# A change to a kernel

A Trainium2 kernel in Tile for eight cores. Each change is traced through the code before it is run; then its result is given, and at the end why.

## The inputs

From the reference program:

~~~python
D_MODEL = 1024
BATCH = 1
SEQ = 256
DEPTH = 2
GRID_W = 64
CTX_LEN = 256
N_MIXERS = 3
N_MOD = 6
EPS = 1e-6
S5_GROUP = 16
S5_GROUPS = D_MODEL // S5_GROUP
S5_STATE = 64
N_DIRS = 2
DT_MIN = 1e-3
DT_MAX = 1e-1
POOL_WINDOWS = (2, 4, 8, 16)
POOL_GROUPS = len(POOL_WINDOWS)
POOL_WIDTH = D_MODEL // POOL_GROUPS
FNET_GROUPS = 4
FNET_WIDTH = D_MODEL // FNET_GROUPS
D_FF = 2816
N_EXPERTS = 8
TOP_K = 2
D_FF_EXPERT = 3584
N_S5_LAYERS = (DEPTH - 1) // N_MIXERS + 1
N_POOL_LAYERS = (DEPTH - 2) // N_MIXERS + 1
N_FNET_LAYERS = (DEPTH - 3) // N_MIXERS + 1
N_DENSE_LAYERS = (DEPTH + 1) // 2
N_MOE_LAYERS = DEPTH // 2
kernel_name = "hybrid_s5_pool_fourier_moe_dit"
~~~

The reference program's inputs, by name, type and shape, before any split over the cores:

~~~text
x: bfloat16 [1, 256, 1024]
c: bfloat16 [1, 1024]
ctx: bfloat16 [1, 256, 1024]
c_ctx: bfloat16 [1024]
ada_w: bfloat16 [2, 1024, 6144]
ada_b: bfloat16 [2, 6144]
norm_mix: bfloat16 [2, 1024]
norm_ffn: bfloat16 [2, 1024]
norm_final: bfloat16 [1024]
s5_lambda_re: bfloat16 [1, 2, 64, 64]
s5_lambda_im: bfloat16 [1, 2, 64, 64]
s5_log_step: bfloat16 [1, 2, 64]
s5_b_re: bfloat16 [1, 2, 64, 64, 16]
s5_b_im: bfloat16 [1, 2, 64, 64, 16]
s5_c_re: bfloat16 [1, 2, 64, 16, 64]
s5_c_im: bfloat16 [1, 2, 64, 16, 64]
s5_d: bfloat16 [1, 1024]
s5_glu_w: bfloat16 [1, 1024, 1024]
s5_glu_b: bfloat16 [1, 1024]
pool_w: bfloat16 [1, 4, 256, 256]
pool_b: bfloat16 [1, 1024]
pool_scale: bfloat16 [1, 1024]
fnet_w: bfloat16 [0, 1024, 1024]
fnet_b: bfloat16 [0, 1024]
ffn_w_gate: bfloat16 [1, 1024, 2816]
ffn_w_up: bfloat16 [1, 1024, 2816]
ffn_w_down: bfloat16 [1, 2816, 1024]
moe_router: bfloat16 [1, 1024, 8]
moe_w_gate: bfloat16 [1, 8, 1024, 3584]
moe_w_up: bfloat16 [1, 8, 1024, 3584]
moe_w_down: bfloat16 [1, 8, 3584, 1024]
~~~

## The kernel

This version passes the check below. Parts that the changes do not touch are left out, as marked.

~~~python
import numpy as np
import ml_dtypes
import concourse.bass as bass
from concourse import mybir
DBG = None
BF = mybir.dt.bfloat16
F32 = mybir.dt.float32
ALU = mybir.AluOpType
# ... lines 9 to 15 stand in the diff
        "s5_lambda_re": g + (None,),
        "s5_lambda_im": g + (None,),
        "s5_log_step": g,
        "s5_b_re": g + (None, None),
        "s5_b_im": g + (None, None),
# ... lines 21 to 32 left out
def _consts():
    kk = np.concatenate([np.arange(9), [0.5], 8.0 * np.arange(64)]).astype(np.float32)
# ... lines 35 to 37 left out
    ident = np.eye(128)
    sel = np.zeros((128, 2, 64))
# ... lines 40 to 55 left out
    ones = np.ones((128, 128))
    bf = np.concatenate([ident, sel.reshape(128, 128)] + pools + [tri, ones], axis=1).astype(ml_dtypes.bfloat16)
    return np.ascontiguousarray(f32), np.ascontiguousarray(bf)
def kernel(tc, ins, outs):
    nc = tc.nc
    V, A, PL, T, SP = nc.vector, nc.scalar, nc.gpsimd, nc.tensor, nc.sync
    out = outs[0]
    dep = mybir.DependencyInfo(mybir.DependencyClass.Sync, mybir.DependencyReason.DATA)
    def after(i, m):
        tc.add_manual_dep(i.ins, m.ins.name, dep, reason="pace")
        return i
    def dump(name, ap):
        if DBG is None:
            return
        t = nc.dram_tensor("dbg_" + name, list(ap.shape), ap.dtype, kind="Internal")
        DBG[name] = "dbg_" + name
        SP.dma_start(out=t[:] if len(ap.shape) == 1 else t[:], in_=ap)
    pid_sp = SP.partition_id()
    pid_v = V.partition_id()
    cf_np, cb_np = _consts()
    cf_d = nc.inline_tensor(cf_np, name="cst_f32")
    cb_d = nc.inline_tensor(cb_np, name="cst_bf16")
# ... lines 78 to 84 left out
    ):
        def psa(shape=(128, 512), dt=F32):
            return PSA.tile(list(shape), dt, name="pa", tag="pa")
        def psb(shape=(128, 1024), dt=F32):
            return PSB.tile(list(shape), dt, name="pb", tag="pb")
        cur = {"A": 57344, "B": 114688, "G": 43008}
        def ralloc(reg, shape, dt, name):
            n = int(np.prod(shape[1:])) * (4 if dt == F32 else 2)
            t = R.tile(list(shape), dt, name=name, tag=name, offset=cur[reg])
            cur[reg] += (n + 31) // 32 * 32
            lim = {"A": 114688, "B": 172032, "G": 57344}[reg]
            assert cur[reg] <= lim, (name, cur[reg])
            return t
        def ct(shape, dt, name, off):
            return C.tile(list(shape), dt, name=name, tag=name, offset=off)
        def pt(shape, dt, name):
            return P.tile(list(shape), dt, name=name, tag=name)
# ... lines 102 to 104 left out
        cf = pt([128, 330], F32, "cf")
        cb = pt([128, 1024], BF, "cb")
        kk = cf[:, 0:74]
        iota = cf[:, 74:330]
        ident = cb[:, 0:128]
        sel = cb[:, 128:256].rearrange("p (s c) -> p s c", s=2)
        poolm = cb[:, 256:768].rearrange("p (w c) -> p w c", w=4)
# ... lines 112 to 129 stand in the diff
        SP.dma_start(out=wm[:, :, 1, :], in_=awv[0][:, :, bass.ds(pid_sp * 128 + 1024, 128)])
        rowt = pt([1, 3, 128], BF, "rowt")
# ... lines 132 to 167 stand in the diff
        V.scalar_tensor_tensor(sc2[:], sct[:], 1.0, ccol[:], ALU.add, ALU.mult)
        scb = pt([128, 8], BF, "scb")
        V.tensor_scalar(scb[:], sc2[:, 1, :], 0.5, None, ALU.mult)
        slhs = ralloc("G", [128, 8, 2, 64], BF, "slhs")
        for j in range(2):
            V.tensor_scalar(slhs[:, :, j, :], sc2[:, j, :].unsqueeze(2).to_broadcast([128, 8, 64]), 0.5, None, ALU.mult)
        lstb = ralloc("G", [8, 128], BF, "lstb")
# ... lines 175 to 182 left out
        lre, lim, dcol = lt[:, 0:8], lt[:, 8:16], lt[:, 24:32]
# ... lines 184 to 190 left out
        a_, yb = small(), small()
        V.tensor_tensor(a_, lre, step, ALU.mult)
        V.scalar_tensor_tensor(yb, lim, 1.0 / (2 * np.pi), step, ALU.mult, ALU.mult)
        th = small()
        A.activation(th, a_, ACTF.Tanh, scale=0.5)
        E = ralloc("G", [128, 8, 9], F32, "E")
        V.tensor_tensor(E[:], a_.unsqueeze(2).to_broadcast([128, 8, 9]), kk[:, 0:9].unsqueeze(1).to_broadcast([128, 8, 9]), ALU.mult)
        A.activation(E[:], E[:], ACTF.Exp)
        em1, t0 = small(), small()
# ... lines 200 to 224 stand in the diff
        V.scalar_tensor_tensor(nr, t1, -2.0, nr, ALU.mult, ALU.add)
        ni = PW[:, 1, :, 1]
        V.tensor_tensor(l2, lre, lre, ALU.mult)
        V.tensor_tensor(t1, lim, lim, ALU.mult)
        V.tensor_tensor(l2, l2, t1, ALU.add)
# ... lines 230 to 238 left out
        Bb = ralloc("G", [128, 2, 8, 16], BF, "Bb")
# ... lines 240 to 247 left out
        Bpad = ralloc("B", [128, 2, 8, 240], BF, "Bpad")
        PL.memset(Bpad[:], 0.0)
        PL.tensor_copy(Bpad[:, :, :, 112:128].rearrange("p a g h -> p (a g) h"), Bb[:].rearrange("p a g h -> p (a g) h"))
        Px = ralloc("A", [128, 2, 8, 9, 16], BF, "Px")
        A.activation(Px[:, 0].rearrange("p g k h -> p (g k) h"), PW[:, 0].rearrange("p g k -> p (g k)").unsqueeze(2).to_broadcast([128, 72, 16]), ACTF.Copy)
        A.activation(Px[:, 1].rearrange("p g k h -> p (g k) h"), PW[:, 1].rearrange("p g k -> p (g k)").unsqueeze(2).to_broadcast([128, 72, 16]), ACTF.Copy)
        m1 = ralloc("A", [128, 8, 9, 16], BF, "m1")
        m2 = ralloc("A", [128, 8, 9, 16], BF, "m2")
        Bp = ralloc("A", [128, 2, 8, 8, 16], BF, "Bp")
        def bx(t, n):
            return t.unsqueeze(2).to_broadcast([128, 8, n, 16])
        for i in range(2):
            V.tensor_tensor(m1[:, :, 0:8], Px[:, 0, :, 0:8], bx(Bb[:, i], 8), ALU.mult)
            V.tensor_tensor(m2[:, :, 0:8], Px[:, 1, :, 0:8], bx(Bb[:, 1 - i], 8), ALU.mult)
# ... lines 262 to 306 stand in the diff
            if s % 2 == 0:
                A.activation(sqs[:, 0, :], X[:, s, :], ACTF.Square, accum_out=ss0[:, s : s + 1])
            else:
                V.scalar_tensor_tensor(sqs[:, 1, :], X[:, s, :], 1.0, X[:, s, :], ALU.mult, ALU.mult, accum_out=ss0[:, s : s + 1])
        def rsq(dst, src, n, shape):
            V.tensor_scalar(dst, src, 1.0 / n, EPS, ALU.mult, ALU.add)
            PL.tensor_tensor(dst, dst, mhalf[:].to_broadcast(shape), ALU.pow)
# ... lines 314 to 326 left out
        for s in range(4):
            V.scalar_tensor_tensor(u[:, :, s, :], X[:, s, bass.ds(pid_v * 128, 128)].rearrange("p (g h) -> p g h", g=8), inv0[:, s : s + 1], modc[:, 1].rearrange("p (g h) -> p g h", g=8), ALU.mult, ALU.mult)
        V.tensor_tensor(u[:], u[:], modc[:, 2].rearrange("p (g h) -> p g h", g=8).unsqueeze(2).to_broadcast([128, 8, 4, 16]), ALU.add)
        xo = ralloc("G", [128, 4, 128], BF, "xo")
        V.tensor_copy(xo[:], X[:, :, bass.ds(pid_v * 128, 128)])
        xT = ct([128, 64, 4], F32, "xT", 7680)
        px = psa((128, 4, 64), BF)
# ... lines 334 to 339 stand in the diff
        V.tensor_copy(vc[:], pv[:])
        pa_ = psa((128, 12))
        for l in range(2):
            for t in range(6):
                for k in range(8):
# ... lines 345 to 350 stand in the diff
                inc = cc.remote_dma_broadcast_einops(dst, src, remote_sem=cc.sems[i], **kw)
                return cc.wait_inc(cc.sems[i], inc, acquire=[dst])
            ag(adag[:], adao[:], 0, "R p f -> S p R f")
            ada = pt([128, 2, 48], F32, "ada")
            for l in range(2):
                V.tensor_copy(ada[:, l].rearrange("p (r t) -> p r t", r=8), adag[:, :, 6 * l : 6 * l + 6])
# ... lines 357 to 367 left out
            wcols = pt([128, 3, 8], F32, "wcols")
            V.scalar_tensor_tensor(wcols[:, 0], ada[:, 0, 32:40], 1.0, vc[:, 8:16], ALU.add, ALU.mult)
            V.scalar_tensor_tensor(wcols[:, 1], ada[:, 1, 8:16], 1.0, vc[:, 0:8], ALU.add, ALU.mult)
            V.scalar_tensor_tensor(wcols[:, 2], ada[:, 1, 32:40], 1.0, vc[:, 16:24], ALU.add, ALU.mult)
            shb = pt([128, 2, 8], BF, "shb")
            V.tensor_copy(shb[:, 0], ada[:, 0, 24:32])
            V.tensor_copy(shb[:, 1], ada[:, 1, 24:32])
# ... lines 375 to 435 stand in the diff
            gt = ct([128, 256], BF, "gt", 16896)
            A.activation(gt[:], pg[:], ACTF.Tanh, bias=glubh[:], scale=0.5)
            gq = ct([128, 256], F32, "gq", 15872)
            V.scalar_tensor_tensor(gq[:], gt[:], 1.0, z[:].rearrange("p c t -> p (c t)"), ALU.add, ALU.mult)
            h1 = ct([128, 256], F32, "h1", 8704)
            V.scalar_tensor_tensor(h1[:], gq[:], gm0h[:], xT[:].rearrange("p c s -> p (c s)"), ALU.mult, ALU.add)
            h1b = ct([128, 256], BF, "h1b", 9728)
            V.tensor_copy(h1b[:], h1[:])
# ... lines 444 to 456 stand in the diff
            V.memset(bcol[:], 0.0)
            for i, wt in enumerate((wfg, wfu)):
                for f, (o, n) in enumerate(FT):
                    for k in range(8):
                        T.matmul(pbias[0:n, 3 * i + f : 3 * i + f + 1], wt[:, k, o : o + n], shb[:, 0, k : k + 1], start=(k == 0), stop=(k == 7))
            for f, (o, n) in enumerate(FT):
# ... lines 463 to 471 stand in the diff
            INV = ct([128, 256], F32, "INV", 14848)
            act = ct([128, 3, 256], BF, "act", 4096)
            ps_g = []
            for f, (o, n) in enumerate(FT):
                p2 = psa((128, 2, 256))
                for i, wt in enumerate((wfg, wfu)):
# ... lines 478 to 486 stand in the diff
                g1 = C.tile([128, 256], F32, name="g1_%d" % f, tag="g1_%d" % f, offset=5632)
                s1 = C.tile([128, 256], BF, name="s1_%d" % f, tag="s1_%d" % f, offset=6656)
                g2 = C.tile([128, 256], F32, name="g2_%d" % f, tag="g2_%d" % f, offset=7168)
                V.tensor_tensor(g1[0:n], p2[0:n, 0, :], INV[0:n], ALU.mult)
                A.activation(s1[0:n], g1[0:n], ACTF.Silu, bias=bcol[0:n, f : f + 1])
                V.tensor_tensor(g2[0:n], p2[0:n, 1, :], INV[0:n], ALU.mult)
                V.scalar_tensor_tensor(act[0:n, f], g2[0:n], bcol[0:n, 3 + f : 4 + f], s1[0:n], ALU.add, ALU.mult)
            ffo = ct([128, 8, 256], BF, "ffo", 10752)
            for m in range(4):
                p2 = psa((128, 2, 256))
# ... lines 497 to 507 left out
            for tt in range(2):
                ts_ = slice(128 * tt, 128 * tt + 128)
                T.matmul(ph2[:, tt], h1b[:, ts_], ident, start=True, stop=False)
                T.matmul(ph2[:, tt], h1l[:, ts_], ident, start=False, stop=False)
                for r in range(8):
                    T.matmul(ph2[:, tt], par[:, r, ts_], dg0[:], start=False, stop=(r == 7))
            h2o = ct([128, 2, 128], BF, "h2o", 5632)
# ... lines 515 to 521 stand in the diff
                for h in range(2):
                    pr_ = psa((128, 512))
                    for q in range(4):
                        k = 4 * h + q
                        gpt = P.tile([128, 128], BF, name="gpt", tag="gpt%d" % (k % 2))
                        V.tensor_scalar(gpt[:], ones, gp[:, v, k : k + 1], None, ALU.mult)
# ... lines 528 to 543 left out
            def inv_of(src, name, scr):
                ss = pt([128, 2], F32, "ss" + name)
                A.activation(scr[:, 0:1024], src[:, 0, :], ACTF.Square, accum_out=ss[:, 0:1])
                V.scalar_tensor_tensor(scr[:, 1024:2048], src[:, 1, :], 1.0, src[:, 1, :], ALU.mult, ALU.mult, accum_out=ss[:, 1:2])
                iv = pt([128, 2], F32, "iv" + name)
# ... lines 549 to 555 stand in the diff
            for tt in range(2):
                V.tensor_scalar(hn[:, tt], h2[:, tt], iv2[:, tt : tt + 1], None, ALU.mult)
            plt_ = ct([128, 8, 256], BF, "plt", 4096)
            for q in range(4):
                pp = psa((128, 2, 256))
# ... lines 561 to 567 left out
            h3 = ct([128, 2, 1024], BF, "h3", 15872)
# ... lines 569 to 595 left out
            selb = pt([128, 2], BF, "selb")
# ... lines 597 to 603 left out
            A.activation(rt[:, 2], rt[:, 1], ACTF.Tanh)
            V.tensor_scalar(rt[:, 2], rt[:, 2], 0.5, 0.5, ALU.mult, ALU.add)
            V.tensor_tensor(rt[:, 2], rt[:, 2], rt[:, 0], ALU.mult)
            V.tensor_tensor(rt[:, 3], rt[:, 0], iv3[:], ALU.mult)
            ppos = psa((128, 2))
            T.matmul(ppos[:, 0:1], tri, selb[:, 0:1], start=True, stop=True)
# ... lines 610 to 615 stand in the diff
                V.tensor_scalar(Pi[:, tt], iota, rt[:, 4, tt : tt + 1], rt[:, 3, tt : tt + 1], ALU.is_equal, ALU.mult)
# ... lines 617 to 684 stand in the diff
                    A.activation(mo[:, 2 * m : 2 * m + 2], p2[:], ACTF.Copy)
            dump("mo", mo[:])
            mp = RB0[:].rearrange("p (r t) -> p r t", r=8)
            ag(mp, mo[:], 5, "R p S f -> S p R f", rearr=True)
            ph4 = psa((128, 2, 128))
            for tt in range(2):
# ... lines 691 to 697 stand in the diff
            SP.dma_start(out=nf[:], in_=ins["norm_final"][:].partition_broadcast(128))
            scr4 = R.tile([128, 2048], BF, name="scr4", tag="scr4", offset=8192)
            iv4 = inv_of(h4, "4", scr4)
            for tt in range(2):
                o = R.tile([128, 1024], BF, name="o%d" % tt, tag="o%d" % tt, offset=16384 + 2048 * tt)
                V.scalar_tensor_tensor(o[:], h4[:, tt], iv4[:, tt : tt + 1], nf[:], ALU.mult, ALU.mult)
                SP.dma_start(out=out[0, 128 * tt : 128 * tt + 128, :], in_=o[:])
~~~

## The check

Each version is built for the chip and then run in the instruction-level simulator with its race detector on. The run must end, and the outputs must be finite and agree with the reference within bounds. A version can fail by a data race, a semaphore race, a deadlock, NaN or inf, wrong values, a read of memory that it has not written, or a refusal by the build. The simulator fills memory that was never written with NaN and refuses most reads of bytes that still belong to an earlier tile. Tile gives a tile its slot at its first write; tiles of one tag take their slots in the order in which the code first writes them, while other ready work may be reordered; a deadlock over slots is found when the kernel is built.

## Change 1, to the kernel above

~~~diff
--- before.py
+++ after.py
@@ -9,7 +9,6 @@
 ACTF = mybir.ActivationFunctionType
 S3 = ("core_a", "core_b", "hbm")
 EPS = 1e-6
-CAP = 128
 def input_shard_spec():
     g = (None, None, S3)
     return {
@@ -112,18 +111,25 @@
         tri = cb[:, 768:896]
         ones = cb[:, 896:1024]
         ccol = pt([128, 2, 8], BF, "ccol")
-        SP.dma_start(out=ccol[:, 0, :], in_=ins["c_ctx"][:].rearrange("(p k) -> p k", k=8))
-        SP.dma_start(out=ccol[:, 1, :], in_=ins["c"][0].rearrange("(p k) -> p k", k=8))
         lam = ralloc("G", [8, 2, 128], BF, "lam")
         lst = pt([8, 2], BF, "lst")
+        SP.dma_start(out=lst[:], in_=ins["s5_log_step"][0].rearrange("d g -> g d"))
         SP.dma_start(out=lam[:, 0, :].rearrange("g (d p) -> g d p", d=2), in_=ins["s5_lambda_re"][0].rearrange("d g p -> g d p"))
         SP.dma_start(out=lam[:, 1, :].rearrange("g (d p) -> g d p", d=2), in_=ins["s5_lambda_im"][0].rearrange("d g p -> g d p"))
-        SP.dma_start(out=lst[:], in_=ins["s5_log_step"][0].rearrange("d g -> g d"))
-        SP.dma_start(out=cb[:], in_=cb_d[:])
-        SP.dma_start(out=cf[:], in_=cf_d[:])
+        A.dma_start(out=cb[:, 0:128], in_=cb_d[:, 0:128])
+        A.dma_start(out=cf[:, 0:74], in_=cf_d[:, 0:74])
+        dsb = pt([8, 16], BF, "dsb")
+        SP.dma_start(out=dsb[:], in_=ins["s5_d"][0].rearrange("(g h) -> g h", g=8))
+        A.dma_start(out=ccol[:, 0, :], in_=ins["c_ctx"][:].rearrange("(p k) -> p k", k=8))
+        A.dma_start(out=ccol[:, 1, :], in_=ins["c"][0].rearrange("(p k) -> p k", k=8))
         X = ralloc("B", [128, 4, 1024], BF, "X")
         SP.dma_start(out=X[0:64], in_=ins["ctx"][0].rearrange("(p s) n -> p s n", s=4))
         SP.dma_start(out=X[64:128], in_=ins["x"][0].rearrange("(p s) n -> p s n", s=4))
+        Bsb = ralloc("G", [128, 2, 8, 16], BF, "Bsb")
+        Csb = ralloc("G", [128, 2, 128], BF, "Csb")
+        for d in range(2):
+            for i, n in enumerate(("s5_b_re", "s5_b_im")):
+                SP.dma_start(out=Bsb[64 * d : 64 * d + 64, i], in_=ins[n][0, d].rearrange("g p h -> p g h"))
         wm = ralloc("A", [128, 8, 2, 128], BF, "wm")
         awv = [ins["ada_w"][l].rearrange("(p k) n -> p k n", k=8) for l in range(2)]
         SP.dma_start(out=wm[:, :, 0, :], in_=awv[0][:, :, bass.ds(pid_sp * 128, 128)])
@@ -132,36 +138,61 @@
         SP.dma_start(out=rowt[:, 0, :], in_=ins["ada_b"][0:1, bass.ds(pid_sp * 128, 128)])
         SP.dma_start(out=rowt[:, 1, :], in_=ins["ada_b"][0:1, bass.ds(pid_sp * 128 + 1024, 128)])
         SP.dma_start(out=rowt[:, 2, :], in_=ins["norm_mix"][0:1, bass.ds(pid_sp * 128, 128)])
-        Bsb = ralloc("G", [128, 2, 8, 16], BF, "Bsb")
-        Csb = ralloc("G", [128, 2, 128], BF, "Csb")
-        for d in range(2):
-            for i, n in enumerate(("s5_b_re", "s5_b_im")):
-                SP.dma_start(out=Bsb[64 * d : 64 * d + 64, i], in_=ins[n][0, d].rearrange("g p h -> p g h"))
         for i, n in enumerate(("s5_c_re", "s5_c_im")):
             for d in range(2):
                 SP.dma_start(out=Csb[:, i, 64 * d : 64 * d + 64], in_=ins[n][0, d].rearrange("g h p -> (g h) p"))
-        dsb = pt([8, 16], BF, "dsb")
-        SP.dma_start(out=dsb[:], in_=ins["s5_d"][0].rearrange("(g h) -> g h", g=8))
+        A.dma_start(out=cb[:, 128:1024], in_=cb_d[:, 128:1024])
+        awb = ralloc("A", [128, 2, 8, 768], BF, "awb")
+        for l in range(2):
+            for h in range(2):
+                SP.dma_start(out=awb[:, l, 4 * h : 4 * h + 4], in_=awv[l][:, 4 * h : 4 * h + 4, bass.ds(pid_sp * 768, 768)])
         vr = ralloc("G", [53, 128], BF, "vr")
+        for l in range(2):
+            SP.dma_start(out=vr[41 + 6 * l : 47 + 6 * l], in_=ins["ada_b"][l, bass.ds(pid_sp * 768, 768)].rearrange("(t p) -> t p", p=128))
         SP.dma_start(out=vr[0:8], in_=ins["norm_mix"][1].rearrange("(k p) -> k p", p=128))
         SP.dma_start(out=vr[8:24], in_=ins["norm_ffn"][:].rearrange("l (k p) -> (l k) p", p=128))
         SP.dma_start(out=vr[24:32], in_=ins["pool_b"][0].rearrange("(k p) -> k p", p=128))
         SP.dma_start(out=vr[32:40], in_=ins["pool_scale"][0].rearrange("(k p) -> k p", p=128))
         SP.dma_start(out=vr[40:41], in_=ins["s5_glu_b"][:])
-        for l in range(2):
-            SP.dma_start(out=vr[41 + 6 * l : 47 + 6 * l], in_=ins["ada_b"][l, bass.ds(pid_sp * 768, 768)].rearrange("(t p) -> t p", p=128))
-        awb = ralloc("A", [128, 2, 8, 768], BF, "awb")
-        for l in range(2):
-            for h in range(2):
-                SP.dma_start(out=awb[:, l, 4 * h : 4 * h + 4], in_=awv[l][:, 4 * h : 4 * h + 4, bass.ds(pid_sp * 768, 768)])
         gluw = ct([128, 8, 128], BF, "gluw", 5632)
         SP.dma_start(out=gluw[:], in_=ins["s5_glu_w"][0].rearrange("(k p) n -> p k n", p=128))
+        wfg = ralloc("B", [128, 8, 352], BF, "wfg")
+        wfu = ralloc("B", [128, 8, 352], BF, "wfu")
+        wfd = ralloc("B", [128, 3, 1024], BF, "wfd")
+        SP.dma_start(out=wfg[:], in_=ins["ffn_w_gate"][0].rearrange("(k p) n -> p k n", p=128))
+        SP.dma_start(out=wfu[:], in_=ins["ffn_w_up"][0].rearrange("(k p) n -> p k n", p=128))
+        SP.dma_start(out=wfd[:, 0:2], in_=ins["ffn_w_down"][0, 0:256].rearrange("(k p) n -> p k n", p=128))
+        SP.dma_start(out=wfd[0:96, 2], in_=ins["ffn_w_down"][0, 256:352])
         poolw = pt([128, 8, 256], BF, "poolw")
         SP.dma_start(out=poolw[:], in_=ins["pool_w"][0].rearrange("g (k p) n -> p (g k) n", p=128))
         r9f = pt([128, 8, 9], BF, "r9f")
         SP.dma_start(out=r9f[:, :, 0:8], in_=ins["moe_router"][0].rearrange("(k p) e -> p k e", p=128))
+        SP.dma_start(out=cf[:, 74:330], in_=cf_d[:, 74:330])
+        gsrc = ins["moe_w_gate"][0, 0].rearrange("(k p) n -> p k n", p=128)
+        usrc = ins["moe_w_up"][0, 0].rearrange("(k p) n -> p k n", p=128)
+        dsrc = ins["moe_w_down"][0, 0].rearrange("(f p) n -> p f n", p=128)
+        wg, wu, wd = [None] * 4, [None] * 4, [None] * 4
+        def load_gu(i, up, m=None):
+            wl, src, base, nm = (wu, usrc, 57344, "wu%d") if up else (wg, gsrc, 0, "wg%d")
+            t = R.tile([128, 8, 896], BF, name=nm % i, tag=nm % i, offset=base + 14336 * i)
+            for h in range(2):
+                d_ = SP.dma_start(out=t[:, 4 * h : 4 * h + 4], in_=src[:, 4 * h : 4 * h + 4, 896 * i : 896 * i + 896])
+                if m is not None:
+                    after(d_, m)
+            wl[i] = t
+        def load_d(i, m=None):
+            t = R.tile([128, 7, 1024], BF, name="wd%d" % i, tag="wd%d" % i, offset=114688 + 14336 * i)
+            for a_, b_ in ((0, 4), (4, 7)):
+                d_ = SP.dma_start(out=t[:, a_:b_], in_=dsrc[:, 7 * i + a_ : 7 * i + b_, :])
+                if m is not None:
+                    after(d_, m)
+            wd[i] = t
+        load_gu(0, False)
+        load_gu(1, False)
         mhalf = pt([128, 1], F32, "mhalf")
         V.memset(mhalf[:], -0.5)
+        onef = pt([128, 128], F32, "onef")
+        V.memset(onef[:], 1.0)
         sct = pt([128, 2, 8], F32, "sct")
         A.activation(sct[:], ccol[:], ACTF.Tanh, scale=0.5)
         sc2 = pt([128, 2, 8], F32, "sc2")
@@ -200,25 +231,24 @@
         V.tensor_scalar(t0, th, -1.0, 1.0, ALU.mult, ALU.add)
         V.reciprocal(t0, t0)
         V.scalar_tensor_tensor(em1, th, 2.0, t0, ALU.mult, ALU.mult)
-        ph = ralloc("A", [128, 2, 8, 74], F32, "ph")
-        pr = ralloc("A", [128, 2, 8, 74], F32, "pr")
-        V.tensor_tensor(ph[:, 0], yb.unsqueeze(2).to_broadcast([128, 8, 74]), kk.unsqueeze(1).to_broadcast([128, 8, 74]), ALU.mult)
-        V.tensor_scalar(ph[:, 1], ph[:, 0], 0.25, None, ALU.add)
         MG = 12582912.0
-        V.tensor_scalar(pr[:], ph[:], MG, -MG, ALU.add, ALU.add)
-        V.tensor_tensor(ph[:], ph[:], pr[:], ALU.subtract)
         TPI = 6.283185
+        ph = ralloc("A", [128, 2, 8, 64], F32, "ph")
+        pr = ralloc("A", [128, 2, 8, 64], F32, "pr")
+        phs = ralloc("G", [128, 2, 8, 10], F32, "phs")
+        prs = ralloc("G", [128, 2, 8, 10], F32, "prs")
+        def phase(E_, ph_, pr_, k0, k1):
+            n = k1 - k0
+            E_.tensor_tensor(ph_[:, 0], yb.unsqueeze(2).to_broadcast([128, 8, n]), kk[:, k0:k1].unsqueeze(1).to_broadcast([128, 8, n]), ALU.mult)
+            E_.tensor_scalar(ph_[:, 1], ph_[:, 0], 0.25, None, ALU.add)
+            E_.tensor_scalar(pr_[:], ph_[:], MG, -MG, ALU.add, ALU.add)
+            E_.tensor_tensor(ph_[:], ph_[:], pr_[:], ALU.subtract)
+        phase(V, phs, prs, 0, 10)
         tr = ralloc("G", [128, 2, 8, 10], F32, "tr")
-        A.activation(tr[:].rearrange("p a g k -> p (a g) k"), ph[:, :, :, 0:10].rearrange("p a g k -> p (a g) k"), ACTF.Sin, scale=TPI)
-        rot = ct([128, 2, 8, 64], BF, "rot", 0)
-        A.activation(rot[:].rearrange("p a g k -> p (a g) k"), ph[:, :, :, 10:74].rearrange("p a g k -> p (a g) k"), ACTF.Sin, scale=TPI)
-        rs_, rc_ = rot[:, 0], rot[:, 1]
+        A.activation(tr[:].rearrange("p a g k -> p (a g k)"), phs[:].rearrange("p a g k -> p (a g k)"), ACTF.Sin, scale=TPI)
         PW = ralloc("G", [128, 2, 8, 9], F32, "PW")
         V.tensor_tensor(PW[:, 0], E[:], tr[:, 1, :, 0:9], ALU.mult)
         V.tensor_tensor(PW[:, 1], E[:], tr[:, 0, :, 0:9], ALU.mult)
-        Asc = ct([128, 8, 64], F32, "Asc", 2048)
-        PL.tensor_copy(Asc[:], E[:, :, 8:9].to_broadcast([128, 8, 64]))
-        PL.memset(Asc[:, :, 0:1], 0.0)
         nr, t1, t2, l2, kr, ki = small(), small(), small(), small(), small(), small()
         V.tensor_tensor(nr, em1, tr[:, 1, :, 1], ALU.mult)
         V.tensor_tensor(t1, tr[:, 0, :, 9], tr[:, 0, :, 9], ALU.mult)
@@ -262,45 +292,13 @@
             op = ALU.subtract if i == 0 else ALU.add
             V.tensor_tensor(Bp[0:64, i, :, ::-1, :], m1[0:64, :, 0:8], m2[0:64, :, 0:8], op)
             V.tensor_tensor(Bp[64:128, i], m1[64:128, :, 0:8], m2[64:128, :, 0:8], op)
-        Ct = ralloc("G", [128, 2, 8, 16], BF, "Ct")
-        pc = psa((128, 256), BF)
-        for i in range(2):
-            T.transpose(pc[:, 128 * i : 128 * i + 128], Csb[:, i, :], ident)
-        V.tensor_copy(Ct[:].rearrange("p a g h -> p (a g h)"), pc[:])
-        CC = ralloc("B", [128, 2, 8, 17, 16], BF, "CC")
-        PL.memset(CC[0:64, :, :, 0:8, :], 0.0)
-        PL.memset(CC[64:128, :, :, 9:17, :], 0.0)
-        for i in range(2):
-            V.tensor_tensor(m1[:], Px[:, 0], bx(Ct[:, i], 9), ALU.mult)
-            V.tensor_tensor(m2[:], Px[:, 1], bx(Ct[:, 1 - i], 9), ALU.mult)
-            for d in range(2):
-                sl = slice(64 * d, 64 * d + 64)
-                o = CC[sl, i, :, 8:17, :] if d == 0 else CC[sl, i, :, 8::-1, :]
-                V.tensor_tensor(o, m1[sl], m2[sl], ALU.subtract if i == 0 else ALU.add)
-        CY = ralloc("B", [128, 2, 8, 8, 16], BF, "CY")
-        for i in range(2):
-            A.activation(CY[0:64, i], CC[0:64, i, :, 9:17, :], ACTF.Copy)
-            A.activation(CY[64:128, i], CC[64:128, i, :, 0:8, :], ACTF.Copy)
         BpT = ralloc("B", [128, 8, 2, 128], BF, "BpT")
         for q in range(2):
             pb = psb((128, 4, 2, 128), BF)
             for g in range(4):
                 for i in range(2):
                     T.transpose(pb[:, g, i, :], Bp[:, i, 4 * q + g].rearrange("p k h -> p (k h)"), ident)
-            V.tensor_copy(BpT[:, 4 * q : 4 * q + 4].rearrange("p g i c -> p (g i c)"), pb[:].rearrange("p g i c -> p (g i c)"))
-        Bpn = Bpad
-        V.tensor_scalar(Bpad[:, 1, :, 112:128], Bb[:, 1], -1.0, None, ALU.mult)
-        Tg = ralloc("B", [128, 8, 128], BF, "Tg")
-        for q in range(2):
-            pT = psa((128, 4, 128))
-            for g in range(4):
-                n = 0
-                for s in range(8):
-                    for i in range(2):
-                        T.matmul(pT[:, g, :], Bpn[:, i, 4 * q + g, 112 - 16 * s : 240 - 16 * s], CC[:, i, 4 * q + g, 8 - s : 16 - s, :], start=(n == 0), stop=(n == 15))
-                        n += 1
-            for g in range(4):
-                V.scalar_tensor_tensor(Tg[:, 4 * q + g, :], ident, dcol[:, 4 * q + g : 4 * q + g + 1], pT[:, g, :], ALU.mult, ALU.add)
+            A.activation(BpT[:, 4 * q : 4 * q + 4].rearrange("p g i c -> p (g i c)"), pb[:].rearrange("p g i c -> p (g i c)"), ACTF.Copy)
         sqs = ralloc("B", [128, 2, 1024], BF, "sqs")
         ss0 = pt([128, 4], F32, "ss0")
         for s in range(4):
@@ -334,6 +332,73 @@
         for s in range(4):
             T.transpose(px[:, s, :], xo[64:128, s, :], ident[64:128, 64:128])
         V.tensor_copy(xT[:], px[:].rearrange("p s c -> p c s"))
+        rot = ct([128, 2, 8, 64], BF, "rot", 0)
+        phase(PL, ph, pr, 10, 74)
+        A.activation(rot[:].rearrange("p a g k -> p (a g k)"), ph[:].rearrange("p a g k -> p (a g k)"), ACTF.Sin, scale=TPI)
+        rs_, rc_ = rot[:, 0], rot[:, 1]
+        Asc = ct([128, 8, 64], F32, "Asc", 2048)
+        PL.tensor_copy(Asc[:], E[:, :, 8:9].to_broadcast([128, 8, 64]))
+        PL.memset(Asc[:, :, 0:1], 0.0)
+        U = ct([128, 8, 64], BF, "U", 4096)
+        pu = psa((128, 8, 64))
+        for g in range(8):
+            for sh in range(2):
+                T.matmul(pu[64 * sh : 64 * sh + 64, g, :], u[:, g].rearrange("p s h -> p (s h)"), sel[:, sh, :], start=True, stop=True)
+        V.tensor_copy(U[:], pu[:])
+        dump("U", U[:])
+        end_a = cur["A"]
+        cur["A"] = 57344 + 28672
+        Ssb = ralloc("A", [128, 2, 512], BF, "Ssb")
+        w = ralloc("A", [128, 2, 512], BF, "w")
+        tm = ralloc("A", [128, 4, 512], BF, "tm")
+        cur["A"] = end_a
+        G = ralloc("A", [128, 2, 8, 64], BF, "G")
+        H = ralloc("A", [128, 2, 8, 32], BF, "H")
+        ysb = ralloc("A", [32, 8, 8, 16], BF, "ysb")
+        for i in range(2):
+            pS = psa((128, 8, 64))
+            for g in range(8):
+                T.matmul(pS[0:64, g, :], BpT[:, g, i, 0:64], U[:, g, :], start=True, stop=True)
+                ur = U[:, g, :].rearrange("p (b c) -> p b c", b=2)[:, :, ::-1]
+                T.matmul(pS[64:128, g, :], BpT[:, g, i, 64:128], ur, start=True, stop=True)
+            A.activation(Ssb[:, i], pS[:].rearrange("p g c -> p (g c)"), ACTF.Copy)
+        rsf, rcf = rs_.rearrange("p g c -> p (g c)"), rc_.rearrange("p g c -> p (g c)")
+        V.tensor_tensor(tm[:, 0], Ssb[:, 0], rcf, ALU.mult)
+        V.tensor_tensor(tm[:, 1], Ssb[:, 1], rsf, ALU.mult)
+        V.tensor_tensor(w[:, 0], tm[:, 0], tm[:, 1], ALU.add)
+        V.tensor_tensor(tm[:, 2], Ssb[:, 1], rcf, ALU.mult)
+        V.tensor_tensor(tm[:, 3], Ssb[:, 0], rsf, ALU.mult)
+        V.tensor_tensor(w[:, 1], tm[:, 2], tm[:, 3], ALU.subtract)
+        for i in range(2):
+            V.tensor_tensor_scan(G[:, i].rearrange("p g c -> p (g c)"), Asc[:].rearrange("p g c -> p (g c)"), w[:, i], 0.0, ALU.mult, ALU.add)
+        tm2 = tm[:].rearrange("p a (g c) -> p a g c", g=8)[:, :, :, 0:32]
+        V.tensor_tensor(tm2[:, 0], G[:, 0, :, 31:63], rc_[:, :, 31:63], ALU.mult)
+        V.tensor_tensor(tm2[:, 1], G[:, 1, :, 31:63], rs_[:, :, 31:63], ALU.mult)
+        V.tensor_tensor(tm2[:, 2], G[:, 0, :, 31:63], rs_[:, :, 31:63], ALU.mult)
+        V.tensor_tensor(tm2[:, 3], G[:, 1, :, 31:63], rc_[:, :, 31:63], ALU.mult)
+        V.tensor_tensor(H[0:64, 0], tm2[0:64, 0], tm2[0:64, 1], ALU.subtract)
+        V.tensor_tensor(H[64:128, 0, :, ::-1], tm2[64:128, 0], tm2[64:128, 1], ALU.subtract)
+        V.scalar_tensor_tensor(H[0:64, 1], tm2[0:64, 2], -1.0, tm2[0:64, 3], ALU.mult, ALU.subtract)
+        V.scalar_tensor_tensor(H[64:128, 1, :, ::-1], tm2[64:128, 2], -1.0, tm2[64:128, 3], ALU.mult, ALU.subtract)
+        Ct = ralloc("G", [128, 2, 8, 16], BF, "Ct")
+        pc = psa((128, 256), BF)
+        for i in range(2):
+            T.transpose(pc[:, 128 * i : 128 * i + 128], Csb[:, i, :], ident)
+        V.tensor_copy(Ct[:].rearrange("p a g h -> p (a g h)"), pc[:])
+        CC = ralloc("B", [128, 2, 8, 17, 16], BF, "CC")
+        PL.memset(CC[0:64, :, :, 0:8, :], 0.0)
+        PL.memset(CC[64:128, :, :, 9:17, :], 0.0)
+        for i in range(2):
+            V.tensor_tensor(m1[:], Px[:, 0], bx(Ct[:, i], 9), ALU.mult)
+            V.tensor_tensor(m2[:], Px[:, 1], bx(Ct[:, 1 - i], 9), ALU.mult)
+            for d in range(2):
+                sl = slice(64 * d, 64 * d + 64)
+                o = CC[sl, i, :, 8:17, :] if d == 0 else CC[sl, i, :, 8::-1, :]
+                V.tensor_tensor(o, m1[sl], m2[sl], ALU.subtract if i == 0 else ALU.add)
+        CY = ralloc("B", [128, 2, 8, 8, 16], BF, "CY")
+        for i in range(2):
+            A.activation(CY[0:64, i], CC[0:64, i, :, 9:17, :], ACTF.Copy)
+            A.activation(CY[64:128, i], CC[64:128, i, :, 0:8, :], ACTF.Copy)
         pv = psa((128, 53), BF)
         T.transpose(pv[:], vr[:], ident[0:53, 0:53])
         vc = pt([128, 53], F32, "vc")
@@ -345,6 +410,33 @@
                     T.matmul(pa_[:, 6 * l + t : 6 * l + t + 1], awb[:, l, k, 128 * t : 128 * t + 128], scb[:, k : k + 1], start=(k == 0), stop=(k == 7))
         adao = pt([128, 12], F32, "adao")
         V.tensor_tensor(adao[:], pa_[:], vc[:, 41:53], ALU.add)
+        Bpn = Bpad
+        V.tensor_scalar(Bpad[:, 1, :, 112:128], Bb[:, 1], -1.0, None, ALU.mult)
+        Tg = ralloc("B", [128, 8, 128], BF, "Tg")
+        for q in range(2):
+            pT = psa((128, 4, 128))
+            for g in range(4):
+                n = 0
+                for s in range(8):
+                    for i in range(2):
+                        T.matmul(pT[:, g, :], Bpn[:, i, 4 * q + g, 112 - 16 * s : 240 - 16 * s], CC[:, i, 4 * q + g, 8 - s : 16 - s, :], start=(n == 0), stop=(n == 15))
+                        n += 1
+            for g in range(4):
+                V.scalar_tensor_tensor(Tg[:, 4 * q + g, :], ident, dcol[:, 4 * q + g : 4 * q + g + 1], pT[:, g, :], ALU.mult, ALU.add)
+        pY = psb((32, 8, 128))
+        for g in range(8):
+            T.matmul(pY[:, g, :], U[:, g, 32:64], Tg[:, g, :], start=True, stop=False)
+            for i in range(2):
+                T.matmul(pY[:, g, :], H[:, i, g, :], CY[:, i, g].rearrange("p t h -> p (t h)"), start=False, stop=(i == 1))
+        yv = ysb[:].rearrange("c t g h -> c g t h")
+        V.tensor_copy(yv[:, 0:4], pY[:, 0:4, :].rearrange("c g (t h) -> c g t h", t=8))
+        A.activation(yv[:, 4:8], pY[:, 4:8, :].rearrange("c g (t h) -> c g t h", t=8), ACTF.Copy)
+        pz = psa((128, 8, 32), BF)
+        for t in range(8):
+            T.transpose(pz[:, t, :], ysb[:, t].rearrange("c g h -> c (g h)"), ident[0:32, 0:32])
+        z = ct([128, 32, 8], BF, "z", 5120)
+        A.activation(z[:], pz[:].rearrange("p t c -> p c t"), ACTF.Gelu_apprx_tanh)
+        dump("z", z[:])
         with tc.collective(replica_groups=[list(range(8))], shared_outs=[RB0[:], RB1[:], adag[:]], sems=7) as cc:
             def ag(dst, src, i, pat, rearr=False):
                 kw = {"rearrange": pat} if rearr else {"repeat": pat}
@@ -375,61 +467,8 @@
             gp = pt([128, 2, 8], F32, "gp")
             V.tensor_tensor(gp[:, 0], ada[:, 1, 16:24], vc[:, 32:40], ALU.mult)
             V.tensor_tensor(gp[:, 1], gp[:, 0], vc[:, 24:32], ALU.mult)
-            U = ct([128, 8, 64], BF, "U", 4096)
-            pu = psa((128, 8, 64))
-            for g in range(8):
-                for sh in range(2):
-                    T.matmul(pu[64 * sh : 64 * sh + 64, g, :], u[:, g].rearrange("p s h -> p (s h)"), sel[:, sh, :], start=True, stop=True)
-            V.tensor_copy(U[:], pu[:])
-            dump("U", U[:])
-            cur["A"] = 57344 + 28672
-            Ssb = ralloc("A", [128, 2, 512], BF, "Ssb")
-            w = ralloc("A", [128, 2, 512], BF, "w")
-            tm = ralloc("A", [128, 4, 512], BF, "tm")
-            G = ralloc("A", [128, 2, 8, 64], BF, "G")
-            H = ralloc("A", [128, 2, 8, 32], BF, "H")
-            ysb = ralloc("A", [32, 8, 8, 16], BF, "ysb")
-            for i in range(2):
-                pS = psa((128, 8, 64))
-                for g in range(8):
-                    T.matmul(pS[0:64, g, :], BpT[:, g, i, 0:64], U[:, g, :], start=True, stop=True)
-                    ur = U[:, g, :].rearrange("p (b c) -> p b c", b=2)[:, :, ::-1]
-                    T.matmul(pS[64:128, g, :], BpT[:, g, i, 64:128], ur, start=True, stop=True)
-                A.activation(Ssb[:, i], pS[:].rearrange("p g c -> p (g c)"), ACTF.Copy)
-            rsf, rcf = rs_.rearrange("p g c -> p (g c)"), rc_.rearrange("p g c -> p (g c)")
-            V.tensor_tensor(tm[:, 0], Ssb[:, 0], rcf, ALU.mult)
-            V.tensor_tensor(tm[:, 1], Ssb[:, 1], rsf, ALU.mult)
-            V.tensor_tensor(w[:, 0], tm[:, 0], tm[:, 1], ALU.add)
-            V.tensor_tensor(tm[:, 2], Ssb[:, 1], rcf, ALU.mult)
-            V.tensor_tensor(tm[:, 3], Ssb[:, 0], rsf, ALU.mult)
-            V.tensor_tensor(w[:, 1], tm[:, 2], tm[:, 3], ALU.subtract)
-            for i in range(2):
-                V.tensor_tensor_scan(G[:, i].rearrange("p g c -> p (g c)"), Asc[:].rearrange("p g c -> p (g c)"), w[:, i], 0.0, ALU.mult, ALU.add)
-            tm2 = tm[:].rearrange("p a (g c) -> p a g c", g=8)[:, :, :, 0:32]
-            V.tensor_tensor(tm2[:, 0], G[:, 0, :, 31:63], rc_[:, :, 31:63], ALU.mult)
-            V.tensor_tensor(tm2[:, 1], G[:, 1, :, 31:63], rs_[:, :, 31:63], ALU.mult)
-            V.tensor_tensor(tm2[:, 2], G[:, 0, :, 31:63], rs_[:, :, 31:63], ALU.mult)
-            V.tensor_tensor(tm2[:, 3], G[:, 1, :, 31:63], rc_[:, :, 31:63], ALU.mult)
-            V.tensor_tensor(H[0:64, 0], tm2[0:64, 0], tm2[0:64, 1], ALU.subtract)
-            V.tensor_tensor(H[64:128, 0, :, ::-1], tm2[64:128, 0], tm2[64:128, 1], ALU.subtract)
-            V.scalar_tensor_tensor(H[0:64, 1], tm2[0:64, 2], -1.0, tm2[0:64, 3], ALU.mult, ALU.subtract)
-            V.scalar_tensor_tensor(H[64:128, 1, :, ::-1], tm2[64:128, 2], -1.0, tm2[64:128, 3], ALU.mult, ALU.subtract)
-            pY = psb((32, 8, 128))
-            for g in range(8):
-                T.matmul(pY[:, g, :], U[:, g, 32:64], Tg[:, g, :], start=True, stop=False)
-                for i in range(2):
-                    T.matmul(pY[:, g, :], H[:, i, g, :], CY[:, i, g].rearrange("p t h -> p (t h)"), start=False, stop=(i == 1))
-            yv = ysb[:].rearrange("c t g h -> c g t h")
-            V.tensor_copy(yv[:, 0:4], pY[:, 0:4, :].rearrange("c g (t h) -> c g t h", t=8))
-            A.activation(yv[:, 4:8], pY[:, 4:8, :].rearrange("c g (t h) -> c g t h", t=8), ACTF.Copy)
-            pz = psa((128, 8, 32), BF)
-            for t in range(8):
-                T.transpose(pz[:, t, :], ysb[:, t].rearrange("c g h -> c (g h)"), ident[0:32, 0:32])
-            z = ct([128, 32, 8], BF, "z", 5120)
-            A.activation(z[:], pz[:].rearrange("p t c -> p c t"), ACTF.Gelu_apprx_tanh)
-            dump("z", z[:])
             zall = RB0[:].rearrange("p (r t) -> p r t", r=8)
-            ag(zall, z[:].rearrange("p c t -> p (c t)"), 1, "R p f -> S p R f")
+            w1 = ag(zall, z[:].rearrange("p c t -> p (c t)"), 1, "R p f -> S p R f")
             pg = psa((128, 256))
             for k in range(8):
                 T.matmul(pg[:], gluw[:, k, :], zall[:, k, :], start=(k == 0), stop=(k == 7))
@@ -444,13 +483,6 @@
             h1l = ct([128, 256], BF, "h1l", 10240)
             V.tensor_tensor(h1l[:], h1[:], h1b[:], ALU.subtract)
             dump("h1", h1[:])
-            wfg = ralloc("B", [128, 8, 352], BF, "wfg")
-            wfu = ralloc("B", [128, 8, 352], BF, "wfu")
-            wfd = ralloc("B", [128, 3, 1024], BF, "wfd")
-            SP.dma_start(out=wfg[:], in_=ins["ffn_w_gate"][0].rearrange("(k p) n -> p k n", p=128))
-            SP.dma_start(out=wfu[:], in_=ins["ffn_w_up"][0].rearrange("(k p) n -> p k n", p=128))
-            SP.dma_start(out=wfd[:, 0:2], in_=ins["ffn_w_down"][0, 0:256].rearrange("(k p) n -> p k n", p=128))
-            SP.dma_start(out=wfd[0:96, 2], in_=ins["ffn_w_down"][0, 256:352])
             FT = [(0, 128), (128, 128), (256, 96)]
             pbias = psa((128, 6))
             bcol = pt([128, 6], F32, "bcol")
@@ -463,9 +495,12 @@
                 V.tensor_copy(bcol[0:n, f::3], pbias[0:n, f::3])
             for k in range(8):
                 V.tensor_scalar(wfg[:, k], wfg[:, k], wcols[:, 0, k : k + 1], None, ALU.mult)
-                PL.tensor_scalar(wfu[:, k], wfu[:, k], wcols[:, 0, k : k + 1], None, ALU.mult)
+                A.activation(wfu[:, k], wfu[:, k], ACTF.Copy, scale=wcols[:, 0, k : k + 1])
             hall = RB1[:].rearrange("p (r t) -> p r t", r=8)
-            ag(hall, h1b[:], 2, "R p f -> S p R f")
+            w2 = ag(hall, h1b[:], 2, "R p f -> S p R f")
+            load_gu(2, False, w2)
+            load_gu(3, False, w2)
+            load_gu(0, True, w2)
             sq = ct([128, 8, 256], BF, "sq", 0)
             V.tensor_tensor(sq[:], hall, hall, ALU.mult)
             pss = psa((128, 256))
@@ -478,9 +513,18 @@
                     for k in range(8):
                         T.matmul(p2[0:n, i, :], wt[:, k, o : o + n], hall[:, k, :], start=(k == 0), stop=(k == 7))
                 if f == 0:
-                    for k in range(8):
-                        T.matmul(pss[:], ones, sq[:, k, :], start=(k == 0), stop=(k == 7))
-                    rsq(INV[:], pss[:], 1024, [128, 256])
+                    for tt in range(2):
+                        for k in range(8):
+                            T.matmul(pss[:, tt : tt + 1], sq[:, k, 128 * tt : 128 * tt + 128], ones[:, 0:1], start=(k == 0), stop=(k == 7))
+                    ivf = pt([128, 2], F32, "ivf")
+                    rsq(ivf[:], pss[:, 0:2], 1024, [128, 2])
+                    dgi = ct([128, 2, 128], F32, "dgi", 15872)
+                    for tt in range(2):
+                        V.tensor_scalar(dgi[:, tt], ident, ivf[:, tt : tt + 1], None, ALU.mult)
+                    pin = psa((128, 256))
+                    for tt in range(2):
+                        T.matmul(pin[:, 128 * tt : 128 * tt + 128], onef[:], dgi[:, tt], start=True, stop=True)
+                    A.activation(INV[:], pin[:], ACTF.Copy)
                 ps_g.append(p2)
             for f, (o, n) in enumerate(FT):
                 p2 = ps_g[f]
@@ -515,7 +559,12 @@
             V.tensor_copy(h2o[:], ph2[:])
             h2 = RB1[:].rearrange("p (t c) -> p t c", t=2)
             h2r = RB1[:].rearrange("p (t r c) -> p t r c", t=2, r=8)
-            ag(h2r, h2o[:], 4, "R p t f -> S p t R f")
+            w4 = ag(h2r, h2o[:], 4, "R p t f -> S p t R f")
+            load_gu(1, True, w4)
+            load_gu(2, True, w4)
+            load_gu(3, True, w4)
+            for i in range(4):
+                load_d(i, w4)
             gpr = ct([128, 1024], F32, "gpr", 0)
             gbr = ct([128, 1024], BF, "gbr", 8192)
             for v in range(2):
@@ -549,7 +598,7 @@
                 rsq(iv[:], ss[:], 1024, [128, 2])
                 return iv
             hb = ct([128, 2, 1024], BF, "hb", 10752)
-            PL.tensor_tensor(hb[:], h2, gbr[:].unsqueeze(1).to_broadcast([128, 2, 1024]), ALU.add)
+            V.tensor_tensor(hb[:], h2, gbr[:].unsqueeze(1).to_broadcast([128, 2, 1024]), ALU.add)
             scr2 = ct([128, 2048], BF, "scr2", 15872)
             iv2 = inv_of(h2, "2", scr2)
             hn = ct([128, 2, 1024], BF, "hn", 0)
@@ -610,6 +659,25 @@
             T.matmul(ppos[:, 1:2], tri, selb[:, 1:2], start=True, stop=False)
             T.matmul(ppos[:, 1:2], ones, selb[:, 0:1], start=False, stop=True)
             V.tensor_copy(rt[:, 4], ppos[:])
+            pn = psa((128, 2))
+            T.matmul(pn[:, 0:1], ones, selb[:, 0:1], start=True, stop=False)
+            T.matmul(pn[:, 0:1], ones, selb[:, 1:2], start=False, stop=True)
+            nf_ = pt([128, 2], F32, "nf_")
+            ni_ = pt([128, 2], mybir.dt.int32, "ni_")
+            V.tensor_scalar(nf_[:, 0:1], pn[:, 0:1], 1.0, None, ALU.max)
+            V.tensor_scalar(nf_[:, 1:2], pn[:, 0:1], 128.5, 511.0, ALU.is_ge, ALU.mult)
+            V.tensor_scalar(nf_[:, 1:2], nf_[:, 1:2], 1.0, None, ALU.add)
+            V.tensor_copy(ni_[:], nf_[:])
+            rn1 = T.value_load(ni_[0:1, 0:1], min_val=1, max_val=256)
+            rn2 = T.value_load(ni_[0:1, 1:2], min_val=1, max_val=512)
+            sr1, sr2 = T.shape_register(0), T.shape_register(1)
+            mv1 = T.move_shape([sr1], [[(1, rn1)]])
+            mv2 = T.move_shape([sr2], [[(1, rn2)]])
+            ndep = mybir.DependencyInfo(mybir.DependencyClass.NoSync, mybir.DependencyReason.DATA)
+            def dmm(o, l, r_, sr, mv, **kw):
+                i_ = T.matmul(o.shape_from_register(sr), l, r_.shape_from_register(sr), **kw)
+                tc.add_manual_dep(i_.ins, mv.ins.name, ndep, reason="shape")
+                return i_
             Pi = ct([128, 2, 256], BF, "Pi", 6144)
             Pw = ct([128, 2, 256], BF, "Pw", 7168)
             for tt in range(2):
@@ -617,68 +685,55 @@
             for tt in range(2):
                 V.tensor_scalar(Pw[:, tt], iota, rt[:, 4, tt : tt + 1], rt[:, 2, tt : tt + 1], ALU.is_equal, ALU.mult)
             dump("lg", lg[:])
-            wg, wu, wd = [], [], []
-            gsrc = ins["moe_w_gate"][0, 0].rearrange("(k p) n -> p k n", p=128)
-            usrc = ins["moe_w_up"][0, 0].rearrange("(k p) n -> p k n", p=128)
-            dsrc = ins["moe_w_down"][0, 0].rearrange("(f p) n -> p f n", p=128)
-            for i in range(4):
-                t = R.tile([128, 8, 896], BF, name="wg%d" % i, tag="wg%d" % i, offset=14336 * i)
-                SP.dma_start(out=t[:], in_=gsrc[:, :, 896 * i : 896 * i + 896])
-                wg.append(t)
-            for i in range(4):
-                t = R.tile([128, 8, 896], BF, name="wu%d" % i, tag="wu%d" % i, offset=57344 + 14336 * i)
-                SP.dma_start(out=t[:], in_=usrc[:, :, 896 * i : 896 * i + 896])
-                wu.append(t)
-            for i in range(4):
-                t = R.tile([128, 7, 1024], BF, name="wd%d" % i, tag="wd%d" % i, offset=114688 + 14336 * i)
-                SP.dma_start(out=t[:], in_=dsrc[:, 7 * i : 7 * i + 7, :])
-                wd.append(t)
-            ysum = []
-            pco = None
-            ybs, pwts = [], []
-            for ps in range(2):
-                cs = slice(CAP * ps, CAP * ps + CAP)
-                xs = ct([128, 8, CAP], BF, "xs%d" % ps, 4096)
-                for q in range(2):
-                    pxs = psa((128, 4, CAP))
-                    for j in range(4):
-                        k = 4 * q + j
-                        for tt in range(2):
-                            T.matmul(pxs[:, j], h3[:, tt, 128 * k : 128 * k + 128], Pi[:, tt, cs], start=(tt == 0), stop=(tt == 1))
-                    for j in range(4):
-                        k = 4 * q + j
-                        V.tensor_scalar(xs[:, k], pxs[:, j], wcols[:, 2, k : k + 1], ada[:, 1, 24 + k : 25 + k], ALU.mult, ALU.add)
-                pwt = ct([128, 256], BF, "pwt%d" % ps, 2048 + 4096 * 0 + (512 * ps))
-                ppw = psa((128, 256), BF)
+            h3o = poolw[:, 2].rearrange("p (t c) -> p t c", t=2)
+            V.tensor_copy(h3o[:], h3[:, :, bass.ds(pid_v * 128, 128)])
+            pgs = [psa((128, 2, 256)) for _ in range(4)]
+            py2 = psb((128, 1024))
+            for t_ in pgs:
+                V.memset(t_[:], 0.0)
+            V.memset(py2[:], 0.0)
+            xs = ct([128, 8, 256], BF, "xs", 0)
+            for q in range(4):
+                for j in range(2):
+                    k = 2 * q + j
+                    for tt in range(2):
+                        dmm(pgs[q][:, j], h3[:, tt, 128 * k : 128 * k + 128], Pi[:, tt], sr1, mv1, start=(tt == 0), stop=(tt == 1))
+                    if j == 0:
+                        V.tensor_scalar(xs[:, k], pgs[q][:, j], wcols[:, 2, k : k + 1], ada[:, 1, 24 + k : 25 + k], ALU.mult, ALU.add)
+                    else:
+                        A.activation(xs[:, k], pgs[q][:, j], ACTF.Identity, scale=wcols[:, 2, k : k + 1], bias=ada[:, 1, 24 + k : 25 + k])
+            pwt = poolw[:, 0:2]
+            ppw = psb((128, 2, 256), BF)
+            for sl_ in range(2):
                 for tt in range(2):
-                    T.transpose(ppw[0:CAP, 128 * tt : 128 * tt + 128], Pw[:, tt, cs], ident)
-                V.tensor_copy(pwt[0:CAP], ppw[0:CAP])
-                am = ct([128, 28, CAP], BF, "am%d" % ps, 8192)
-                for b in range(7):
-                    pgt = psa((128, 4, CAP))
-                    put = psa((128, 4, CAP))
-                    for pp_, wl in ((pgt, wg), (put, wu)):
-                        for j in range(4):
-                            f = 4 * b + j
-                            for k in range(8):
-                                T.matmul(pp_[:, j], wl[f // 7][:, k, 128 * (f % 7) : 128 * (f % 7) + 128], xs[:, k], start=(k == 0), stop=(k == 7))
-                    A.activation(am[:, 4 * b : 4 * b + 4], pgt[:], ACTF.Silu)
-                    V.tensor_tensor(am[:, 4 * b : 4 * b + 4], am[:, 4 * b : 4 * b + 4], put[:], ALU.mult)
-                py = psb((128, 1024))
-                for hh in range(2):
-                    for f in range(28):
-                        T.matmul(py[0:CAP, 512 * hh : 512 * hh + 512], am[:, f], wd[f // 7][:, f % 7, 512 * hh : 512 * hh + 512], start=(f == 0), stop=(f == 27))
-                yb_ = ct([128, 1024], BF, "yb%d" % ps, 0 if ps == 0 else 6144)
-                V.tensor_copy(yb_[0:CAP, 0:512], py[0:CAP, 0:512])
-                A.activation(yb_[0:CAP, 512:1024], py[0:CAP, 512:1024], ACTF.Copy)
-                ybs.append(yb_)
-                pwts.append(pwt)
+                    T.transpose(ppw[:, sl_, 128 * tt : 128 * tt + 128], Pw[:, tt, 128 * sl_ : 128 * sl_ + 128], ident)
+            V.tensor_copy(pwt[:], ppw[:])
+            am = ct([128, 28, 256], BF, "am", 4096)
+            for b in range(14):
+                pgt, put = pgs[2 * (b % 2)], pgs[2 * (b % 2) + 1]
+                for pp_, wl in ((pgt, wg), (put, wu)):
+                    for j in range(2):
+                        f = 2 * b + j
+                        for k in range(8):
+                            dmm(pp_[:, j], wl[f // 7][:, k, 128 * (f % 7) : 128 * (f % 7) + 128], xs[:, k], sr1, mv1, start=(k == 0), stop=(k == 7))
+                A.activation(am[:, 2 * b : 2 * b + 2], pgt[:], ACTF.Silu)
+                V.tensor_tensor(am[:, 2 * b : 2 * b + 2], am[:, 2 * b : 2 * b + 2], put[:], ALU.mult)
+            py = psb((128, 1024))
+            yb_ = ct([128, 2, 1024], BF, "yb", 0)
+            for hh in range(2):
+                hs = slice(512 * hh, 512 * hh + 512)
+                for f in range(28):
+                    T.matmul(py[:, hs], am[:, f, 0:128], wd[f // 7][:, f % 7, hs], start=(f == 0), stop=(f == 27))
+                for f in range(28):
+                    dmm(py2[:, hs], am[:, f, 128:256], wd[f // 7][:, f % 7, hs], sr2, mv2, start=(f == 0), stop=(f == 27))
+                V.tensor_copy(yb_[:, 0, hs], py[:, hs])
+                A.activation(yb_[:, 1, hs], py2[:, hs], ACTF.Copy)
             mo = R.tile([128, 8, 256], BF, name="mo", tag="mo", offset=0)
             for m in range(4):
                 p2 = psa((128, 2, 256))
                 for j in range(2):
-                    for ps in range(2):
-                        T.matmul(p2[:, j], ybs[ps][0:CAP, 128 * (2 * m + j) : 128 * (2 * m + j) + 128], pwts[ps][0:CAP], start=(ps == 0), stop=(ps == 1))
+                    for sl_ in range(2):
+                        T.matmul(p2[:, j], yb_[:, sl_, 128 * (2 * m + j) : 128 * (2 * m + j) + 128], pwt[:, sl_], start=(sl_ == 0), stop=(sl_ == 1))
                 if m % 2 == 0:
                     V.tensor_copy(mo[:, 2 * m : 2 * m + 2], p2[:])
                 else:
@@ -691,7 +746,7 @@
                 for r in range(8):
                     T.matmul(ph4[:, tt], mp[:, r, 128 * tt : 128 * tt + 128], dg1[:], start=(r == 0), stop=(r == 7))
             h4o = R.tile([128, 2, 128], BF, name="h4o", tag="h4o", offset=4096)
-            V.tensor_tensor(h4o[:], ph4[:], h3[:, :, bass.ds(pid_v * 128, 128)], ALU.add)
+            V.tensor_tensor(h4o[:], ph4[:], h3o[:], ALU.add)
             h4 = RB1[:].rearrange("p (t c) -> p t c", t=2)
             ag(RB1[:].rearrange("p (t r c) -> p t r c", t=2, r=8), h4o[:], 6, "R p t f -> S p t R f")
             nf = R.tile([128, 1024], BF, name="nf", tag="nf", offset=57344)
~~~

### Trace

1. Hunks in order.
   - `CAP` goes.
   - Loads are reordered, some move to `A`, and `cb`/`cf` arrive in two pieces. `wfg`/`wfu`/`wfd` loads move to the start, and `load_gu`/`load_d` are defined with two early calls. `onef` is added.
   - `ph`/`pr` shrink to 64 columns, and `phs`/`prs` come into region G.
   - `BpT` is copied by `A`. The scan moves ahead of the collective, with `CC`, `CY` and `Tg` after parts of it.
   - `wfu` is scaled on `A`.
   - `INV` goes through `ivf`, `dgi` and `pin`.
   - Weight loads are tied to `w2` and `w4`. `hb` goes to `V`.
   - Row counts go into registers. The expert is one pass of 256 slots with `pgs`, `py2`, `pwt` and `h3o`.

2. Split constants: does a reader meet an unwritten column? `cb[:, 0:128]` and `cb[:, 128:1024]` together cover 0 to 1023, and `cf` 0:74 and 74:330 cover 0 to 329. Each load precedes its readers in code: `ident` and `kk` early, `sel` and `ones` after the second, and `iota` only in the router. The Trainium skill states that DMAs from SP and ACT run on the same engines and that a reader needs the completion semaphore. Tile sets that wait.

3. Region B takes no new name. `X` 8192, `Bpad` 7680, `CC` 8704, `CY` 4096, `BpT` 4096, `Tg` 2048, `sqs` 4096, `wfg` 5632, `wfu` 5632, `wfd` 6144 sum to 56320 of 57344. The set is unchanged, so its order does not alter the total. Region G grows by 2 × 640 = 1280. Its printed names come to 8928 of 14336, with the rest left out.

4. Region A: `wm` 4096 and `awb` 24576 make 28672; `ph` and `pr` 4096 each make 36864; `Px` 4608 makes 41472; `m1`, `m2` 2304 each make 46080; `Bp` 4096 makes 50176. `cur["A"] = 57344 + 28672` sets the cursor to the start of `ph`. `Ssb` 2048, `w` 2048, `tm` 4096 take 8192, exactly `ph` plus `pr`. After `cur["A"] = end_a`, `G` 2048, `H` 1024, `ysb` 2048 give 55296 of 57344. That leaves 2048 for any unseen name, and the left-out lines do not show whether one is there.

5. Do the overlays meet live data? `ph` is last read by the `Sin` that fills `rot`, before `Ssb` is first written. `m1`, `m2`, `Px` are still read by the `CC` loop, and now lie outside every overlay because `G` starts at `end_a`. Had `G` stayed after `tm`, it would have covered `Px`.

6. `phase(PL, ph, pr, 10, 74)` works on SBUF operands only (`yb`, `kk`, `ph`, `pr`), so the rule that GpSimd cannot access PSUM is not touched. n = 64 matches the tiles; the first call uses n = 10 for `phs`. `tr` indices 0:9 and 9 stay in range, and `rot` gets `kk` 10..73 as it did.

7. Weight loads. `wg0` and `wg1` cover 0..28672, below G's start of 43008; no printed tile sits there earlier. `wg3` covers 43008..57344, all of G. It is first written after `w2`, when printed G readers (`Ct`, `Bb`, `vr`, `PW`) are already past in code. `wu0` is 57344..71680, inside `wm`/`awb`, whose last printed reader is the `pa_` loop. `wu1` to `wu3` and `wd0` to `wd3` follow `w4`; `wfg`, `wfu`, `wfd` end in the FFN before it. `wd3` ends at 172032. `after` takes `m.ins.name`, and `ag` returns the value of `cc.wait_inc`, whose type is not printed.
   Can these loads hold up their own wait? The `w2` and `w4` waits stand earlier in code than the loads tied to them, so no printed edge turns back.

8. `INV`. `pss[:, tt : tt + 1]` gets stationary `sq[:, k, 128*tt...]` and moving `ones[:, 0:1]`: 128 tokens by one column. For tt = 1 the start clears bits, not data, and column 0 is already finished. `rsq` reads only columns 0:2, both written. `dgi` is diagonal in F32; `onef.T @ dgi` puts token j's value in column j on all partitions. Both operands are F32. `dgi` takes 15872..16896, where `gq` is dead; `INV` ends at 15872.
   PSUM order of first writes is `p2` f=0, `pss`, `pin`, `p2` f=1, `p2` f=2. With four slots the fifth waits for `pss`, whose reader is the first half of `rsq`; nothing in that chain needs the fifth tile.

9. `A.activation(wfu[:, k], ..., ACTF.Copy, scale=wcols...)`: the Trainium skill states that scale may be a per-partition pointer. In place, per k, equal shapes.

10. Counts. `pn` adds both `selb` columns over all partitions by `ones`: n. Column 0 of `nf_` is max(n, 1). Column 1 is 512 if n ≥ 129, else 1. Values fit 1..256 and 1..512. The `V.tensor_copy` to int32 writes both columns before the two `value_load` reads on partition 0. Each `dmm` carries an edge from its `move_shape` on the same engine.

11. Stale columns with n = 64: `pgs` are memset to 0 over 512 columns. The `xs` matmuls write columns 0..63 of each half; 64..255 stay 0, since `start` clears bits and not data. `xs` beyond column 63 is then just the bias, finite. Gate and up matmuls write 0..63 again, so 64..255 remain 0, and `am` there is silu(0) × 0 = 0. First trip b=0 uses `pgs[0]`, `pgs[1]`; b=1 uses 2 and 3; b=13 uses 2 and 3, f = 26, 27. `py` reads all 128 of `am[:, f, 0:128]`, all written. `py2` with register 1 writes only column 0 of each half, a sum of zeros; the rest keeps the memset. With n = 200 the register is 512 and all is computed.
   Is n enough columns, given positions from `tri`? `tri` and `iota` are built in left-out lines; 256 selected tokens in 256 columns fit only with a consistent base, so no fault is shown.

12. PSUM slots in the expert. `pgs` hold four `pa` slots until b=13, and no other `psa` is first written between; `p2` comes after. The `pb` tag has `py2` held while `ppw` and then `py` are written. With two slots `py` waits for `ppw`, freed by the copy to `pwt`. With one slot `ppw` would wait on `py2` forever. The count is left out. Eight banks with 2-bank `pb` tiles allow four `pa` and two `pb`, and nothing printed contradicts this.

13. C overlaps. `xs` 0..4096 and `yb_` 0..4096: `yb_` is written after the last gate matmul. `am` 4096..18432 covers `Pi`, `Pw` (6144..8192) and part of `h3` (15872..19968). All are last read by the `xs` matmuls, the transposes and the `h3o` copy, earlier in code. The late read of `h3` was replaced by `h3o`, which closes it. `poolw[:, 0:2]` and `poolw[:, 2]` are rewritten after the pool matmuls. `pwt` has slots on partitions and 256 tokens, as `mo` needs.

14. Moved block and C: `U` (4096), `z` (5120) now precede the collective's left-out lines; no printed tile there takes those bytes before `ag` 1 reads `z`.

15. Forecast: no printed line carries a certain fault. The remaining doubts are the unseen slot count of `pb`, the 2048 bytes in A, and builder rules for shape registers. The riskiest access is the full-width read of `pgs` and `py2` after matmuls of register width, closed by `V.memset(t_[:], 0.0)` and `V.memset(py2[:], 0.0)`. A pass is expected.

Verdict before the run: it passes the check (chance of passing: 71 in 100).

### Result

The version passed the check.

## Why change 1 passed

A near version deadlocked:

~~~text
concourse.bass_interp.DeadlockException: Deadlock detected!
Tile nf_1986 (needed by I-1987, InstDMACopy from kernel.py::753) is waiting for a slot of tag 'nf' (without tag= or offset=, a tile's tag is its name) of pool 'R' (bufs=1); live tiles on the bytes of that tag's free slots: wu0_852.
Tile h3o_1299 (needed by I-1300, InstTensorCopy from kernel.py::689) is waiting for a slot of tag 'h3o' (without tag= or offset=, a tile's tag is its name) of pool 'C' (bufs=1); live tiles on the bytes of that tag's free slots: h3_1172.
[cut]
~~~

From that version to this one:

~~~diff
--- before.py
+++ after.py
@@ -686,5 +686,5 @@
                 V.tensor_scalar(Pw[:, tt], iota, rt[:, 4, tt : tt + 1], rt[:, 2, tt : tt + 1], ALU.is_equal, ALU.mult)
             dump("lg", lg[:])
-            h3o = ct([128, 2, 128], BF, "h3o", 19456)
+            h3o = poolw[:, 2].rearrange("p (t c) -> p t c", t=2)
             V.tensor_copy(h3o[:], h3[:, :, bass.ds(pid_v * 128, 128)])
             pgs = [psa((128, 2, 256)) for _ in range(4)]
@@ -703,5 +703,5 @@
                     else:
                         A.activation(xs[:, k], pgs[q][:, j], ACTF.Identity, scale=wcols[:, 2, k : k + 1], bias=ada[:, 1, 24 + k : 25 + k])
-            pwt = ct([128, 2, 256], BF, "pwt", 18432)
+            pwt = poolw[:, 0:2]
             ppw = psb((128, 2, 256), BF)
             for sl_ in range(2):
~~~

The easiest place to break is the new copy `V.tensor_copy(h3o[:], h3[:, :, bass.ds(pid_v * 128, 128)])`. It lets `h3` die early, which `am` needs: `am` covers 4096..18432 in pool C and `h3` covers 15872..19968.

The destination must not lie on its own source. In the near version `h3o` was `ct([128, 2, 128], BF, "h3o", 19456)`: 512 bytes, 19456..19968, the last 512 bytes of `h3`. Its slot opens only when `h3` is released, and `h3` is released only after all its accesses, one of which is this copy. The message names that pair: `h3o_1299` waits, live tile `h3_1172`. The wait of `nf_1986` on `wu0_852` is likely a consequence, since the expert that reads `wu0` cannot finish.

`h3o = poolw[:, 2]...` is a view of a tile that already has its slot in pool P, so no slot is asked for. The 256 columns hold 2 × 128, and Tile orders the write after the earlier pool matmul reads.

The moved `pwt` at 18432..19456 also lay on `h3`, but its write follows the other reads of `h3`; alone it would only wait (not run).

The slot at first write comes from the check's statement. Tile makes a tile's release depend on all its accesses, and the message agrees, since it names `h3_1172` as still live when the copy needs its slot.

The trace in hindsight. The forecast was right. Step 13 decided it: it gives `h3` as 15872..19968, sees `am` reach 18432, and has `h3o` and `pwt` in `poolw`. It never asks whether the copy's destination lies on its source, the fault the near version had, and step 15 names another access as riskiest.

The totals 56320, 8928, 50176 and 55296 recount correctly. Steps 3, 4, 11, 12 and 14 lean on left-out lines. The result settles that regions A and G fit, that `pb` has at least two slots, and that the build and simulator accept the shape registers and the `w2`/`w4` edges. It settles nothing about a chip.

To carry over. When a value is copied out so that its tile can be overlaid, compute the byte range of the copy's destination against its source: in one pool at fixed offsets, a new tile overlapping the tile that its first write reads can never get its slot.
